# A change to a kernel

A Trainium2 kernel in Tile. Each change is traced through the code before it is run; then its result is given, and at the end why.

## The inputs

From the reference program:

~~~python
D_MODEL = 1024
BATCH = 1
SEQ = 512
DEPTH = 1
DEC_BATCH = 8
DEC_SEQ = 8
PAST_LEN = 2048
PAGE_SIZE = 128
BRANCH_W = D_MODEL // 2
N_BRANCH = 3
RET_HEADS = 4
RET_DV = BRANCH_W // RET_HEADS
RET_DK = RET_DV // 2
RET_W = RET_HEADS * RET_DV
RET_CHUNK = 128
ATT_HEADS = 8
ATT_KV_HEADS = 2
ATT_DH = BRANCH_W // ATT_HEADS
WINDOW = 128
CONV_DIM = BRANCH_W
CONV_W = 3
D_FF = 4 * D_MODEL
D_PLE = 256
EPS = 1e-6
IN_SPLITS = (RET_HEADS * RET_DK, RET_HEADS * RET_DK, RET_W, RET_W,
             ATT_HEADS * ATT_DH, ATT_KV_HEADS * ATT_DH, ATT_KV_HEADS * ATT_DH,
             CONV_DIM, CONV_DIM, CONV_DIM, N_BRANCH * D_MODEL)
N_IN = sum(IN_SPLITS)
kernel_name = 'hybrid_retention_swa_shortconv_decoder_step'
_drawn_inputs = setup_inputs
def setup_inputs(seed: int = 0) -> dict:
    key = jax.random.key(seed)
    ks = jax.random.split(key, 24)
    f32 = jnp.float32
    win = min(WINDOW, PAST_LEN)
    def nrm(k, shape, scale):
        return jax.random.normal(k, shape, f32) * scale
    def gain(k):
        return 1.0 + 0.05 * jax.random.normal(k, (DEPTH, D_MODEL), f32)
    return {
        'x_prompt': nrm(ks[0], (BATCH, SEQ, D_MODEL), 1.0),
        'x_sample': nrm(ks[1], (DEC_BATCH, DEC_SEQ, D_MODEL), 1.0),
        'p_prompt': nrm(ks[2], (DEPTH, BATCH, SEQ, D_PLE), 1.0),
        'p_sample': nrm(ks[3], (DEPTH, DEC_BATCH, DEC_SEQ, D_PLE), 1.0),
        'state_ret': nrm(ks[4], (DEPTH, DEC_BATCH, RET_HEADS, RET_DK, RET_DV), 1.0),
        'cache_win_k': nrm(ks[5], (DEPTH, DEC_BATCH, win, ATT_KV_HEADS, ATT_DH), 1.0),
        'cache_win_v': nrm(ks[6], (DEPTH, DEC_BATCH, win, ATT_KV_HEADS, ATT_DH), 1.0),
        'state_conv': nrm(ks[7], (DEPTH, DEC_BATCH, CONV_W - 1, CONV_DIM), 1.0),
        'g_mix_pre': gain(ks[8]),
        'w_in': nrm(ks[9], (DEPTH, D_MODEL, N_IN), D_MODEL ** -0.5),
        'conv_w': nrm(ks[10], (DEPTH, CONV_W, CONV_DIM), CONV_W ** -0.5),
        'attn_sinks': nrm(ks[11], (DEPTH, ATT_HEADS), 0.5),
        'w_branch': nrm(ks[12], (DEPTH, N_BRANCH, BRANCH_W, D_MODEL), BRANCH_W ** -0.5),
        'w_out': nrm(ks[13], (DEPTH, D_MODEL, D_MODEL), D_MODEL ** -0.5),
        'g_mix_post': gain(ks[14]),
        'g_ffn_pre': gain(ks[15]),
        'w_ff1': nrm(ks[16], (DEPTH, D_MODEL, D_FF), D_MODEL ** -0.5),
        'w_ff2': nrm(ks[17], (DEPTH, D_FF, D_MODEL), D_FF ** -0.5),
        'g_ffn_post': gain(ks[18]),
        'g_ple': gain(ks[19]),
        'w_ple_gate': nrm(ks[20], (DEPTH, D_MODEL, D_MODEL), D_MODEL ** -0.5),
        'w_ple_proj': nrm(ks[21], (DEPTH, D_PLE, D_MODEL), D_PLE ** -0.5),
    }
def setup_inputs(seed=0):
    import zlib
    import numpy as np
    out = dict(_drawn_inputs(seed))
    spreads = {}
    factors = {'attn_sinks': 4.232, 'g_ple': 23.482}
    for name, (base, spread) in spreads.items():
        noise = np.random.default_rng([zlib.crc32(name.encode()), seed]).standard_normal(out[name].shape)
        drawn = base * np.exp(spread * noise) if base else spread * noise
        out[name] = __import__('jax').numpy.asarray(drawn.astype(out[name].dtype))
    for name, factor in factors.items():
        out[name] = (out[name] * factor).astype(out[name].dtype)
    return out
~~~

## The kernel

This version passes the check below. Parts that the changes do not touch are left out, as marked.

~~~python
from contextlib import ExitStack
import concourse.bass as bass
import concourse.tile as tile
from concourse import mybir
from concourse._compat import with_exitstack
F32 = mybir.dt.float32
F32R = mybir.dt.float32r
AF = mybir.ActivationFunctionType
ALU = mybir.AluOpType
AX = mybir.AxisListType
P = 128
SKEW = 4
WARM = 10
T = 576
H = 288
NP = 512
EPS = 1e-6
SLOPES = [2.0 ** (-(h + 1)) for h in range(8)]
C_IDENT, C_DMASK, C_QDEC, C_KDEC, C_CDEC, C_DMS, C_QDS, C_KDS, C_DIST, C_ATTS, C_END = (
    0, 128, 640, 1152, 1156, 1158, 1414, 1446, 1478, 1734, 2118)
S_G, S_CW, S_SC, S_SINK, S_SINKS, S_END = 0, 40, 52, 116, 124, 125
def panels():
    out = []
    def cols(name, ms):
        for m in ms:
            out.append([(name, k, m) for k in range(8)])
# ... lines 27 to 56 left out
def decoder_step(ctx: ExitStack, tc: tile.TileContext, xT, pT, W, consts, smalls, s0q, s0t, ckT, cv,
                 yT, o_rp, o_rs, o_akT, o_avT, o_ck, o_cv, o_conv):
    nc = tc.nc
    V, A, G, PE = nc.vector, nc.scalar, nc.gpsimd, nc.tensor
    cpool = ctx.enter_context(tc.tile_pool(name="cpool", bufs=1))
    big = ctx.enter_context(tc.tile_pool(name="big", bufs=15))
    wst = ctx.enter_context(tc.tile_pool(name="wst", bufs=2))
    spill = ctx.enter_context(tc.tile_pool(name="spill", bufs=1, space=bass.MemoryType.DRAM))
    whi = ctx.enter_context(tc.tile_pool(name="whi", bufs=3))
    wlo = ctx.enter_context(tc.tile_pool(name="wlo", bufs=3))
    tmp = ctx.enter_context(tc.tile_pool(name="tmp", bufs=5))
    hlf = ctx.enter_context(tc.tile_pool(name="hlf", bufs=3))
    sml = ctx.enter_context(tc.tile_pool(name="sml", bufs=3))
    mixer = ctx.enter_context(ExitStack())
    mpool = mixer.enter_context(tc.tile_pool(name="mpool", bufs=1))
    bgt = mixer.enter_context(tc.tile_pool(name="bgt", bufs=5))
    psum = ctx.enter_context(tc.tile_pool(name="psum", bufs=8, space=bass.MemoryType.PSUM))
    uid = [0]
    def nm(s):
        uid[0] += 1
        return f"{s}{uid[0]}"
    def bigt(dt=F32, s="big"):
        return big.tile([P, 4, T], dt, tag="big", name=nm(s))
    def tmpt(dt=F32):
        return tmp.tile([P, T], dt, tag="tmp", name=nm("tmp"))
    def bgtile(dt=F32):
        return bgt.tile([P, 512], dt, tag="bgt", name=nm("bgt"))
    def bank(s="ps"):
        return psum.tile([P, 512], F32, tag="ps", name=nm(s))
    def halft():
        return hlf.tile([P, H], F32, tag="hlf", name=nm("hlf"))
    class Act8:
        def __init__(self, dt=F32, s="a8", n=2):
            self.t = [bigt(dt, s) for _ in range(n)]
        def __call__(self, k):
            return self.t[k // 4][:, k % 4, :]
# ... lines 93 to 96 left out
    def prep(j, pieces=1, pool=None):
        if j >= len(plan) or j in wprep:
            return
        if pool is None:
            st = wst.tile([P, 8, P], F32, tag="wst", name=nm("wst"))
        else:
            st = pool.tile([P, 8, P], F32, tag="big", name=nm("wst"))
        ph, pl = wpools[nprep[0] % len(wpools)]
        nprep[0] += 1
        hi = ph.tile([P, 8, P], F32R, tag="whi", name=nm("whi"))
        lo = pl.tile([P, 8, P], F32R, tag="wlo", name=nm("wlo"))
# ... lines 108 to 116 left out
    def wtile():
        ph, pl = wpools[nprep[0] % len(wpools)]
        nprep[0] += 1
        return (ph.tile([P, 8, P], F32R, tag="whi", name=nm("whi")), pl.tile([P, 8, P], F32R, tag="wlo", name=nm("wlo")))
    rawpools = [wst]
    nraw = [0]
    def rawtile():
        pool = rawpools[nraw[0] % len(rawpools)]
        nraw[0] += 1
        return pool.tile([P, 8, P], F32, tag="wst", name=nm("wst"))
    def whalves(raw, n=8):
        hi, lo = wtile()
        A.copy(out=hi[:, :n, :], in_=raw[:, :n, :])
        V.tensor_tensor(out=lo[:, :n, :], in0=raw[:, :n, :], in1=hi[:, :n, :].bitcast(F32), op=ALU.subtract)
        return hi, lo
    def load(dst, src):
        nc.sync.dma_start(out=dst.rearrange("p k m -> p (k m)"), in_=src)
    class Pair:
        def __init__(self, j):
            self.w = {}
            self.gen = self.prep(j)
        def prep(self, j):
            Q = 4 * P
# ... lines 140 to 161 left out
    def prep_pairs(js):
        for j in js:
            q = Pair(j)
            groups.append(q)
            yield from q.gen
    def product(bank, w, x, start):
        (hi, lo), s = w
        for j in range(4):
            xh, xl = x(j)
            for i, (lhs, rhs) in enumerate(((hi, xh), (hi, xl), (lo, xh))):
                PE.matmul(bank[:, :H], lhsT=lhs[:, s + j, :], rhs=rhs, start=start and j == 0 and i == 0,
                          stop=j == 3 and i == 2, skip_group_check=True)
    class Operands:
        def __init__(self, xh, xl):
            self.xh, self.xl = xh, xl
            self.s = []
        def make(self, src, j):
# ... lines 179 to 181 left out
            t = stmp.tile([P, 4, H], F32, tag="stmp", name=nm("stmp"))
# ... lines 183 to 191 left out
        def __call__(self, name):
            if name in ("a11", "a12", "a22"):
                k0, h = 4 * (name[2] == "2"), HS[name[1] == "2"]
                return lambda j: (self.xh(k0 + j)[:, h], self.xl(k0 + j)[:, h])
            i = ("s1", "s2", "s3", "x3").index(name)
            return lambda j: (self.s[j][0][:, i, :], self.s[j][1][:, i, :])
# ... lines 198 to 234 left out
    def need(j):
        for _ in prep(j):
            pass
    def nextw(ahead=2):
        j = pos[0]
        for q in range(j, j + ahead + 1):
            need(q)
        pos[0] += 1
        return wprep.pop(j)
    bg = []
    def pump(n=1):
        for _ in range(n):
            while bg:
                try:
                    next(bg[0])
                    break
                except StopIteration:
                    bg.pop(0)
    def drain():
        while bg:
            pump()
    HS = (slice(0, H), slice(H, T))
    def mm(w, kw, ps, xh, xl, first, last):
        hi, lo = w
        for lhs, rhs, s, e in ((hi, xh, first, False), (hi, xl, False, False), (lo, xh, False, last)):
            for i, p in enumerate(ps):
                if p is not None:
                    PE.matmul(p[:, :H], lhsT=lhs[:, kw, :], rhs=rhs[:, HS[i]], start=s, stop=e)
    def unit(w, xh, xl, kws, ks, half=None):
        ps = [bank("pm") if half in (None, i) else None for i in range(2)]
        n = len(ks)
        for q in range(n):
            mm(w, kws[q], ps, xh(ks[q]), xl(ks[q]), q == 0, q == n - 1)
            if q % 4 == 3:
                pump()
        return ps
    def kgroup(ws, xh, xl, half=None):
        ps = [[bank("pm") if half in (None, i) else None for i in range(2)] for _ in ws]
        for k in range(8):
            for w, p in zip(ws, ps):
                mm(w, k, p, xh(k), xl(k), k == 0, k == 7)
        return ps
    ones_d = cpool.tile([P, P], F32, name="ones_d")
    V.memset(ones_d, 1.0 / 1024.0)
    ones_h = mpool.tile([P, P], F32, name="ones_h")
    V.memset(ones_h, 1.0 / 128.0)
    mhalf = cpool.tile([P, 18], F32, name="mhalf")
    V.memset(mhalf, -0.5)
    A.activation(mhalf[:, 17:], mhalf[:, 17:], AF.Copy)
    warm = bank("warm")
    for _ in range(WARM):
        PE.matmul(warm[:, :P], lhsT=ones_d, rhs=ones_d, start=True, stop=True)
    sm = cpool.tile([P, S_END], F32, name="sm")
    A.dma_start(out=sm, in_=smalls)
    X = Act8(F32, "x")
    cst = mpool.tile([P, C_END], F32, name="cst")
    ident = cst[:, C_IDENT:C_IDENT + P]
    def gain(i, k):
        return sm[:, S_G + 8 * i + k:S_G + 8 * i + k + 1]
    def rsqrt(v, w, out, c=1.0):
        nb = w // 32
# ... lines 296 to 298 left out
        a = sml.tile([P, 18], F32, tag="rs_a", name=nm("rs_a"))
        b = sml.tile([P, 18], F32, tag="rs_b", name=nm("rs_b"))
        d = sml.tile([P, 18], F32, tag="rs_d", name=nm("rs_d"))
        a, b, d = a[:, :nb], b[:, :nb], d[:, :nb]
        V.tensor_scalar(a, tv[:, :, 0], EPS, None, op0=ALU.add)
        G.tensor_tensor(out=b, in0=a, in1=mhalf[:, :nb], op=ALU.pow)
        V.scalar_tensor_tensor(d, b, -0.5 * c, b, op0=ALU.mult, op1=ALU.mult)
        V.tensor_tensor(out=d, in0=d, in1=a, op=ALU.mult)
        t2 = tmpt()
        t2v = t2[:, :w].rearrange("p (b q) -> p b q", q=32)
        V.scalar_tensor_tensor(t2v, d.unsqueeze(2).to_broadcast([P, nb, 32]), 1.5 * c,
                               b.unsqueeze(2).to_broadcast([P, nb, 32]), op0=ALU.add, op1=ALU.mult)
        V.transpose(out, t2[:, :w])
    def stats(sq_sum, rb, i):
        p = bank("pb")
        PE.matmul(p[:, :H], lhsT=ones_d, rhs=sq_sum[:, HS[i]], start=True, stop=True)
        rsqrt(p[:, :H], H, rb[:, HS[i]])
    def sqsum(src, k, acc):
        if k == 0:
            A.activation(acc, src, AF.Square)
        else:
            s = tmpt()
            A.activation(s, src, AF.Square)
            V.tensor_tensor(out=acc, in0=acc, in1=s, op=ALU.add)
    def split_gain(src, gi, k, hi, lo):
        A.activation(hi, src, AF.Copy, scale=gain(gi, k))
        V.scalar_tensor_tensor(lo, src, gain(gi, k), hi.bitcast(F32), op0=ALU.mult, op1=ALU.subtract)
    def split(src, hi, lo):
        A.copy(out=hi, in_=src)
        V.tensor_tensor(out=lo, in0=src, in1=hi.bitcast(F32), op=ALU.subtract)
    def times_r(out, ps, r):
        for i in range(2):
            V.tensor_tensor(out=out[:, HS[i]], in0=ps[i][:, :H], in1=r[:, HS[i]], op=ALU.mult)
    ident_k = list(range(8))
    XH, XL = Act8(F32R, "xh"), Act8(F32R, "xl")
    ss = cpool.tile([P, T], F32, tag="ss", name="ss1")
    rb = cpool.tile([P, T], F32, tag="rb", name="rb1")
    with tc.high_priority():
# ... lines 337 to 346 left out
        for _ in prep(2, 1, big):
            pass
    ps_first = kgroup([wprep.pop(0), wprep.pop(1)], XH, XL)
    pos[0] = 2
    for k in range(8):
        sqsum(X(k), k, ss)
    def later(fs):
        for f, a in fs:
            yield
            f(*a)
    raw = []
    for ps in ps_first:
        z = tmpt()
        for i in range(2):
            A.copy(out=z[:, HS[i]], in_=ps[i][:, :H])
        raw.append(z)
    bg.append(later([(stats, (ss, rb, 0)), (stats, (ss, rb, 1))]))
    pump()
    ps_first = [unit(nextw(), XH, XL, ident_k, ident_k)]
    drain()
    nc.sync.dma_start(out=cst, in_=consts)
    def z_unit():
        if ps_first:
            return ps_first.pop(0)
        return unit(nextw(), XH, XL, ident_k, ident_k)
    rq = bigt(F32, "rq")
    rk = bigt(F32, "rk")
    rv = bigt(F32, "rv")
    rg = bigt(F32, "rg")
    G.memset(rq, 0.0)
    for t in range(2):
        for hh in range(2):
            r = slice(64 * hh, 64 * hh + 64)
            V.tensor_tensor(out=rq[r, 2 * t + hh, :], in0=raw[t][r, :], in1=rb[r, :], op=ALU.mult)
    for t in range(2):
        times_r(rk[:, t, :], z_unit(), rb)
    for t in range(4):
        times_r(rv[:, t, :], z_unit(), rb)
    for t in range(4):
        z = tmpt()
        times_r(z, z_unit(), rb)
        th = tmpt()
        A.activation(th, z, AF.Tanh, scale=0.5)
        V.scalar_tensor_tensor(rg[:, t, :], th, 1.0, z, op0=ALU.add, op1=ALU.mult)
    RH, RL = bigt(F32R, "rh"), bigt(F32R, "rl")
    def ret_out(po, w, c0):
        ov = po[:, :4 * w]
        sq = bgtile()
        A.activation(sq[:, :4 * w], ov, AF.Square)
        yield
        yield
        pn = bank("pb")
        PE.matmul(pn[:, :4 * w], lhsT=ones_h, rhs=sq[:, :4 * w], start=True, stop=True)
        rs = bgtile()
        rsqrt(pn[:, :4 * w], 4 * w, rs[:, :4 * w], 0.5)
        t1 = bgtile()
        t1v = t1[:, :4 * w].rearrange("p (h i) -> p h i", h=4)
        V.tensor_tensor(out=t1v, in0=ov.rearrange("p (h i) -> p h i", h=4), in1=rg[:, :, c0:c0 + w], op=ALU.mult)
        V.tensor_tensor(out=t1[:, :4 * w], in0=t1[:, :4 * w], in1=rs[:, :4 * w], op=ALU.mult)
        split(t1v, RH[:, :, c0:c0 + w], RL[:, :, c0:c0 + w])
    def hrow(h):
        return slice(64 * (h % 2), 64 * (h % 2) + 64)
    def ret_gen():
        vt = big.tile([P, 4, T], F32, tag="big", name="vt")
        state = None
        for c in range(4):
            cs = slice(128 * c, 128 * c + 128)
            pv = bank("pb")
            for h in range(4):
                PE.transpose(pv[:, 128 * h:128 * h + 128], rv[:, h, cs], ident)
            vc = vt[:, c, :512]
            A.copy(out=vc, in_=pv)
            pst = bank("pb")
            for h in range(4):
                PE.matmul(pst[:, 128 * h:128 * h + 128], lhsT=rk[:, h // 2, cs], rhs=rq[:, h, cs],
                          start=True, stop=True)
            st = bgtile()
            V.tensor_tensor(out=st, in0=pst, in1=cst[:, C_DMASK:C_DMASK + 512], op=ALU.mult)
            pk = bank("pb")
            for hp in range(2):
                PE.transpose(pk[:, 128 * hp:128 * hp + 128], rk[:, hp, cs], ident)
            kd = bgtile()
            V.tensor_tensor(out=kd[:, :256].rearrange("p (h d) -> p h d", h=4),
                            in0=pk[:, :256].rearrange("p (h d) -> p h d", h=4),
                            in1=cst[:, C_KDEC:C_KDEC + 4].unsqueeze(2).to_broadcast([P, 4, 64]), op=ALU.mult)
            if c:
                qd = bgtile().rearrange("p (h i) -> p h i", h=4)
                V.tensor_tensor(out=qd, in0=rq[:, :, cs],
                                in1=cst[:, C_QDEC:C_QDEC + 512].rearrange("p (h i) -> p h i", h=4), op=ALU.mult)
            yield
            yield
            po = bank("pb")
            for h in range(4):
                o = po[:, 128 * h:128 * h + 128]
                PE.matmul(o, lhsT=vc[:, 128 * h:128 * h + 128], rhs=st[:, 128 * h:128 * h + 128], start=True, stop=c == 0)
                if c:
                    PE.matmul(o, lhsT=state[:, h // 2, :], rhs=qd[:, h, :], start=False, stop=True)
            yield
            yield
            pu = bank("pb")
            for h in range(4):
                PE.matmul(pu[hrow(h), 128 * (h // 2):128 * (h // 2) + 128], lhsT=kd[:, 64 * h:64 * h + 64],
                          rhs=vc[:, 128 * h:128 * h + 128], start=True, stop=True)
            new = mpool.tile([P, 2, P], F32, tag="rstate", name=nm("rstate"), bufs=2)
            if c == 0:
                A.copy(out=new, in_=pu[:, :256].rearrange("p (h e) -> p h e", h=2))
            else:
                for hp in range(2):
                    V.scalar_tensor_tensor(new[:, hp, :], state[:, hp, :], cst[:, C_CDEC + hp:C_CDEC + hp + 1],
                                           pu[:, 128 * hp:128 * hp + 128], op0=ALU.mult, op1=ALU.add)
            state = new
            yield from ret_out(po, 128, 128 * c)
            yield
            yield
        G.dma_start(out=o_rp, in_=state)
        ts = slice(NP, T)
        pv = bank("pb")
        for h in range(4):
            PE.transpose(pv[:64, 128 * h:128 * h + 128], rv[:, h, ts], ident)
        vs = bgtile()
        A.copy(out=vs[:64, :], in_=pv[:64, :])
        pst = bank("pb")
        for h in range(4):
            PE.matmul(pst[:64, 64 * h:64 * h + 64], lhsT=rk[:, h // 2, ts], rhs=rq[:, h, ts],
                      start=True, stop=True)
        st = bgtile()
        V.tensor_tensor(out=st[:64, :256], in0=pst[:64, :256], in1=cst[:64, C_DMS:C_DMS + 256], op=ALU.mult)
        qbd = st[:, 256:].rearrange("p (h b g i) -> p h b g i", h=2, b=8, g=2)
        for h in range(4):
            V.tensor_tensor(out=qbd[:, h // 2, :, h % 2, :], in0=rq[:, h, ts].rearrange("p (b i) -> p b i", b=8),
                            in1=cst[:, C_QDS + 8 * h:C_QDS + 8 * h + 8].unsqueeze(1).to_broadcast([P, 8, 8]),
                            op=ALU.mult)
        yield
        yield
        pk = bank("pb")
        for hp in range(2):
            PE.transpose(pk[:64, 128 * hp:128 * hp + 128], rk[:, hp, ts], ident)
        ks = bgtile()
        A.copy(out=ks[:64, :256], in_=pk[:64, :256])
        po = bank("pb")
        for h in range(4):
            PE.matmul(po[:, 64 * h:64 * h + 64], lhsT=vs[:64, 128 * h:128 * h + 128], rhs=st[:64, 64 * h:64 * h + 64],
                      start=h == 0, stop=False, skip_group_check=True)
        yield
        yield
        pov = po[:, :256].rearrange("p (h b i) -> p h b i", h=4, b=8)
        for hp in range(2):
            for q in range(2):
                s0 = bgtile()
                nc.sync.dma_start(out=s0, in_=s0q[:, hp, 4 * q:4 * q + 4, :].rearrange("p b e -> p (b e)"))
                for b in range(4):
                    PE.matmul(pov[:, 2 * hp:2 * hp + 2, 4 * q + b, :], lhsT=s0[:, 128 * b:128 * b + 128],
                              rhs=qbd[:, hp, 4 * q + b, :, :], start=False, stop=True, skip_group_check=True)
                yield
                yield
        yield from ret_out(po, 64, NP)
        yield
        yield
        for h in range(4):
            kx = bgtile()
            V.tensor_tensor(out=kx[:64, :].rearrange("p (b d) -> p b d", b=8),
                            in0=ks[:64, 64 * h:64 * h + 64].unsqueeze(1).to_broadcast([64, 8, 64]),
                            in1=cst[:64, C_KDS + 8 * h:C_KDS + 8 * h + 8].unsqueeze(2).to_broadcast([64, 8, 64]),
                            op=ALU.mult)
            s0 = bgtile()
            nc.sync.dma_start(out=s0, in_=s0t[:, h, :])
            yield
            yield
            pu = bank("pb")
            PE.matmul(pu, lhsT=vs[:64, 128 * h:128 * h + 128], rhs=kx[:64, :], start=True, stop=True)
            cd = float((1.0 - 2.0 ** (-5.0 - h)) ** 8)
            V.scalar_tensor_tensor(s0, s0, cd, pu, op0=ALU.mult, op1=ALU.add)
            G.dma_start(out=o_rs[:, h, :], in_=s0)
    bg.append(ret_gen())
    CH, CL = bigt(F32R, "ch"), bigt(F32R, "cl")
    co = mpool.tile([P, 4, 18], F32, name="co")
    def conv_tile(t):
        def tap(j):
            return sm[:, S_CW + 3 * t + j:S_CW + 3 * t + j + 1]
        cc = tmpt()
        times_r(cc, z_unit(), rb)
        u = mpool.tile([P, 594], F32, tag="ubuf", name=nm("ubuf"), bufs=1)
        us = u[:, 514:].rearrange("p (b j) -> p b j", j=10)
        G.memset(u[:, 0:2], 0.0)
        G.tensor_copy(out=us[:, :, 0:2], in_=sm[:, S_SC + 16 * t:S_SC + 16 * t + 16].rearrange("p (b j) -> p b j", j=2))
        z = tmpt()
        times_r(z, z_unit(), rb)
        V.tensor_tensor(out=u[:, 2:514], in0=z[:, :NP], in1=cc[:, :NP], op=ALU.mult)
        V.tensor_tensor(out=us[:, :, 2:10], in0=z[:, NP:].rearrange("p (b j) -> p b j", j=8),
# ... lines 536 to 542 left out
        G.tensor_copy(out=co[:, t, 0:2], in_=u[:, 512:514])
        G.tensor_copy(out=co[:, t, 2:18].rearrange("p (b j) -> p b j", j=2), in_=us[:, :, 8:10])
        cb = tmpt()
        times_r(cb, z_unit(), rb)
        V.tensor_tensor(out=y, in0=y, in1=cb, op=ALU.mult)
        split(y, CH[:, t, :], CL[:, t, :])
    for t in range(4):
        conv_tile(t)
    G.dma_start(out=o_conv, in_=co)
    def grow(g):
        return slice(64 * g, 64 * g + 64)
    def softmax(sv, nh, sink):
        mx = mpool.tile([P, 8], F32, tag="mx", name=nm("mx"), bufs=3)[:, :nh]
        nmx = mpool.tile([P, 8], F32, tag="nmx", name=nm("nmx"), bufs=3)[:, :nh]
        den = mpool.tile([P, 8], F32, tag="den", name=nm("den"), bufs=3)[:, :nh]
        es = mpool.tile([P, 8], F32, tag="es", name=nm("es"), bufs=3)[:, :nh]
        V.tensor_reduce(out=mx, in_=sv, axis=AX.X, op=ALU.max)
        V.tensor_tensor(out=mx, in0=mx, in1=sink, op=ALU.max)
# ... lines 561 to 563 left out
        V.tensor_tensor(out=es, in0=sink, in1=nmx, op=ALU.add)
        A.activation(es, es, AF.Exp)
        V.tensor_tensor(out=den, in0=den, in1=es, op=ALU.add)
# ... lines 567 to 569 left out
    def att_inputs():
        akv = bigt(F32, "akv")
        ak, av = akv[:, 0, :], akv[:, 1, :]
        avt = akv[:, 2:4, :].rearrange("p a b -> p (a b)")
        aq = bigt(F32, "aq")
        times_r(ak, z_unit(), rb)
        G.dma_start(out=o_akT, in_=ak[:, 384:])
        times_r(av, z_unit(), rb)
        G.dma_start(out=o_avT, in_=av[:, 384:])
        for t in range(4):
            ps = z_unit()
            for i in range(2):
                V.scalar_tensor_tensor(aq[:, t, HS[i]], ps[i][:, :H], 0.125, rb[:, HS[i]], op0=ALU.mult, op1=ALU.mult)
        return ak, av, avt, aq
    def att_gen(ak, av, avt, aq):
        AH, AL = ahl
        for q in range(2):
            pv = bank("pb")
            cs = range(4) if q == 0 else range(4, 5)
            for i, c in enumerate(cs):
                w = 128 if c < 4 else 64
                PE.transpose(pv[:w, 128 * i:128 * i + 128], av[:, 128 * c:128 * c + w], ident)
            if q == 0:
                A.copy(out=avt[:, :512], in_=pv)
            else:
                A.copy(out=avt[:64, 512:640], in_=pv[:64, :128])
        sink = sm[:, S_SINK:S_SINK + 8]
        def scores(n):
            w = 128 if n == 0 else 256
            k0 = max(0, 128 * (n - 1))
            s = bigt(F32, "s").rearrange("p a b -> p (a b)")[:, :8 * w].rearrange("p (h k) -> p h k", h=8)
            dist = cst[:, C_DIST + 256 - w:C_DIST + 256]
            for t in range(0, 4, 2):
                p = [bank("pb") for g in range(2)]
                for i in range(2):
                    for g in range(2):
                        PE.matmul(p[g][:, i * w:i * w + w], lhsT=aq[grow(g), t + i, 128 * n:128 * n + 128],
                                  rhs=ak[grow(g), k0:k0 + w], start=True, stop=True)
                for i in range(2):
                    for g in range(2):
                        h = 4 * g + t + i
                        V.scalar_tensor_tensor(s[:, h, :], dist, -SLOPES[h], p[g][:, i * w:i * w + w],
                                               op0=ALU.mult, op1=ALU.add)
                yield
            softmax(s, 8, sink)
            return s
        def values(n, s):
            nk = 1 if n == 0 else 2
            po = bank("pb")
            todo = []
            def product():
                kh, g, sb = todo.pop(0)
                chunk = n - nk + 1 + kh
                PE.matmul(po[grow(g), :], lhsT=avt[:, 128 * chunk + 64 * g:128 * chunk + 64 * g + 64], rhs=sb,
                          start=kh == 0, stop=kh == nk - 1)
            for kh in range(nk):
                for g in range(2):
                    pt = bank("pb")
                    for t in range(4):
                        PE.transpose(pt[:, 128 * t:128 * t + 128], s[:, 4 * g + t, 128 * kh:128 * kh + 128], ident)
                    sb = bgtile()
                    A.copy(out=sb, in_=pt)
                    if todo:
                        product()
                    todo.append((kh, g, sb))
                    yield
            product()
            pv = po.rearrange("p (t q) -> p t q", t=4)
            cs = slice(128 * n, 128 * n + 128)
            split(pv, AH[:, :, cs], AL[:, :, cs])
        ckv = bigt(F32, "ckv").rearrange("p a b -> p (a b)")[:, :2048]
        ck = ckv[:, :1024].rearrange("p (b s) -> p b s", b=8)
        cvv = ckv[:, 1024:].rearrange("p (b s) -> p b s", b=8)
        nc.sync.dma_start(out=ck, in_=ckT)
        nc.sync.dma_start(out=cvv, in_=cv)
        aqs = avt[:, 640:896]
        V.tensor_copy(out=aqs.rearrange("p (b t i) -> p t b i", b=8, t=4),
                      in_=aq[:, :, NP:].rearrange("p t (b i) -> p t b i", b=8))
        yield
        sq = [bgtile()[:, :384].rearrange("p (n k) -> p n k", n=2) for _ in range(2)]
        for q in range(2):
            p = bank("pb")
            for n in (2 * q, 2 * q + 1):
                c0 = 192 * (n % 2)
                for j in range(4):
                    b, g = 2 * n + j // 2, j % 2
                    lhs = aqs[grow(g), 32 * b:32 * b + 32]
                    PE.matmul(p[32 * j:32 * j + 32, c0:c0 + 128], lhsT=lhs, rhs=ck[grow(g), b, :], start=True, stop=True,
                              tile_position=(64 * g, 32 * j))
                for j in range(4):
                    b, g = 2 * n + j // 2, j % 2
                    lhs = aqs[grow(g), 32 * b:32 * b + 32]
                    PE.matmul(p[32 * j:32 * j + 32, c0 + 128:c0 + 192], lhsT=lhs, rhs=ak[grow(g), NP:], start=True,
                              stop=True, tile_position=(64 * g, 32 * j))
            pq = p[:, :384].rearrange("p (n k) -> p n k", n=2)
            V.tensor_tensor(out=sq[q][:, :, :128], in0=pq[:, :, :128],
                            in1=cst[:, C_ATTS:C_ATTS + 128].unsqueeze(1).to_broadcast([P, 2, 128]), op=ALU.add)
            V.tensor_tensor(out=sq[q][:, :, 128:], in0=pq[:, :, 128:],
                            in1=cst[:, C_ATTS + 128 + 128 * q:C_ATTS + 256 + 128 * q].rearrange("p (n k) -> p n k", n=2),
                            op=ALU.add)
            softmax(sq[q], 2, sm[:, S_SINKS:S_SINKS + 1].to_broadcast([P, 2]))
            yield
        yield
        pt = bank("pb")
        for n in range(4):
            PE.transpose(pt[:, 128 * n:128 * n + 128], sq[n // 2][:, n % 2, :128], ident)
        sc = bgtile()
        A.copy(out=sc, in_=pt)
        pt = bank("pb")
        for n in range(4):
            PE.transpose(pt[:64, 128 * n:128 * n + 128], sq[n // 2][:, n % 2, 128:], ident)
        sn = bgtile()
        A.copy(out=sn[:64, :], in_=pt[:64, :])
        yield
        po = bank("pb")
        snv = sn.rearrange("p (n b g c) -> p n b g c", n=4, b=2, g=2)
        for g in range(2):
            PE.matmul(po[grow(g), :256].rearrange("p (a c) -> p a c", a=8), lhsT=avt[:64, 512 + 64 * g:576 + 64 * g],
                      rhs=snv[:64, :, :, g, :].rearrange("p n b c -> p (n b) c"),
                      start=True, stop=False, skip_group_check=True)
        for b in range(8):
            for g in range(2):
                c0 = 128 * (b // 2) + 64 * (b % 2) + 32 * g
                PE.matmul(po[grow(g), 32 * b:32 * b + 32], lhsT=cvv[:, b, 64 * g:64 * g + 64], rhs=sc[:, c0:c0 + 32],
                          start=False, stop=True, skip_group_check=True)
        pv = po[:, :256].rearrange("p (b t i) -> p t b i", b=8, t=4)
        y = bgtile()
        yv = y[:, :256].rearrange("p (t b i) -> p t b i", t=4, b=8)
        A.copy(out=yv, in_=pv)
        y4 = y[:, :256].rearrange("p (t c) -> p t c", t=4)
        split(y4, AH[:, :, NP:], AL[:, :, NP:])
        G.dma_start(out=o_ck, in_=ck[:, :, 8:])
        G.dma_start(out=o_cv, in_=cvv[8:, :, :])
# ... lines 703 to 711 left out
    for n, name in enumerate(("conv", "ret", "att")):
        if n == 1:
            att_in = att_inputs()
            drain()
            ahl = bh_bl["att"] = bigt(F32R, "ah"), bigt(F32R, "al")
            bg.append(att_gen(*att_in))
        if n == 2:
            drain()
            MH, ML = Act8(F32R, "mh"), Act8(F32R, "ml")
        bh, bl = bh_bl[name]
        wb = None
        for m in range(8):
            gps = unit(nextw(), XH, XL, ident_k, ident_k)
            z = tmpt()
            times_r(z, gps, rb)
            A.activation(z, z, AF.Tanh, scale=0.5)
            if m % 2 == 0:
# ... lines 729 to 739 left out
    xhi = ctx.enter_context(tc.tile_pool(name="xhi", bufs=2))
    xlo = ctx.enter_context(tc.tile_pool(name="xlo", bufs=2))
    xst = ctx.enter_context(tc.tile_pool(name="xst", bufs=2))
    stmp = ctx.enter_context(tc.tile_pool(name="stmp", bufs=1))
# ... lines 744 to 749 left out
    def pp_inputs():
        php = bigt(F32R, "php")
        PH, PL = php[:, 0:2, :], php[:, 2:4, :]
        for k in range(2):
            t = tmpt()
            nc.sync.dma_start(out=t, in_=pT[:, k, :])
            A.activation(PH[:, k, :], t, AF.Copy, scale=0.5)
            V.scalar_tensor_tensor(PL[:, k, :], t, 0.5, PH[:, k, :].bitcast(F32), op0=ALU.mult, op1=ALU.subtract)
        return PH, PL
    def pp_unit(w, m, pp, PH, PL):
        ps = unit(w, lambda k: PH[:, k, :], lambda k: PL[:, k, :], [2 * m, 2 * m + 1], range(2))
        for i in range(2):
            A.copy(out=pp[:, m, HS[i]], in_=ps[i][:, :H])
    def addsq(ssx, src, i, first):
        if first:
            A.activation(ssx[:, HS[i]], src, AF.Square)
        else:
            t = halft()
            A.activation(t, src, AF.Square)
            V.tensor_tensor(out=ssx[:, HS[i]], in0=ssx[:, HS[i]], in1=t, op=ALU.add)
    def handover(hin, lin, evac, src, gn, tag, nxt):
        php = pp_inputs()
        pp = bigt(F32, "pp")
        pps.append(pp)
        XH, XL = Act8(F32R, "xh" + tag), Act8(F32R, "xl" + tag)
        ra = cpool.tile([P, T], F32, tag="rb", name="ra" + tag)
        rn = cpool.tile([P, T], F32, tag="rn", name="rn" + tag)
        ssn = cpool.tile([P, T], F32, tag="ssn", name="ssn" + tag)
        def residual(i, ks):
            with tc.high_priority():
                for k in ks:
                    h, t = HS[i], halft()
                    V.tensor_tensor(out=t, in0=src(k)[:, h], in1=ra[:, h], op=ALU.mult)
                    V.tensor_tensor(out=X1(k)[:, h], in0=X1(k)[:, h], in1=t, op=ALU.add)
                    split_gain(X1(k)[:, h], gn, k, XH(k)[:, h], XL(k)[:, h])
        def squares(i):
            for k in range(8):
                addsq(ssn, X1(k)[:, HS[i]], i, k == 0)
# ... lines 788 to 806 left out
        w, pa, pb = [], [], []
        for q in range(SKEW):
            w.append(nextw(2 if q < 2 else 0))
            residual(1, (2 * q, 2 * q + 1))
            pa.append(unit(w[q], XH, XL, ident_k, ident_k, 0))
            if q == 2:
                squares(0)
# ... lines 814 to 816 left out
        for q in range(SKEW):
            pb.append(unit(w[q], XH, XL, ident_k, ident_k, 1))
            if q == 1:
                stats(ssn, rn, 0)
# ... lines 821 to 823 left out
        need(pos[0] + 1)
        bg.append(later([(stats, (ssn, rn, 1))]))
        pump()
        p4 = unit(nextw(), XH, XL, ident_k, ident_k)
        for q in range(SKEW):
            nxt(q, pb[q], rn, 1)
        for i in range(2):
            nxt(SKEW, p4, rn, i)
        return XH, XL, rn
    mix = Act8(F32, "mix")
    def evac_mix(m, ps, half=None):
        for i in range(2):
            if half in (None, i):
                A.activation(mix(m)[:, HS[i]], ps[i][:, :H], AF.Copy, scale=gain(1, m))
                addsq(evac_mix.ss, ps[i][:, :H], i, m == 0)
    evac_mix.ss = cpool.tile([P, T], F32, tag="ss", name="ss2")
# ... lines 840 to 842 left out
    def evac_f(m, ps, half=None, c=3):
        for i in range(2):
            if half in (None, i):
                fm = f(m)[:, HS[i]]
                if c == 0:
                    A.copy(out=fm, in_=ps[i][:, :H])
                else:
                    V.tensor_tensor(out=fm, in0=fm, in1=ps[i][:, :H], op=ALU.add)
                if c == 3:
                    addsq(evac_f.ss, fm, i, m == 0)
                    A.activation(fm, fm, AF.Copy, scale=gain(3, m))
    evac_f.ss = cpool.tile([P, T], F32, tag="ss", name="ss4")
    def evac_a(m, ps, r, half=None):
        h = slice(0, T) if half is None else HS[half]
        t = tmpt()
        for i in range(2):
            if half in (None, i):
                V.scalar_tensor_tensor(t[:, HS[i]], ps[i][:, :H], 0.0, r[:, HS[i]], op0=ALU.max, op1=ALU.mult)
        A.activation(fhl[0](m)[:, h], t[:, h], AF.Square)
        V.tensor_tensor(out=t[:, h], in0=t[:, h], in1=t[:, h], op=ALU.mult)
        V.tensor_tensor(out=fhl[1](m)[:, h], in0=t[:, h], in1=fhl[0](m)[:, h].bitcast(F32), op=ALU.subtract)
    def evac_y(m, ps, r, i):
        z = halft()
        V.tensor_tensor(out=z, in0=ps[i][:, :H], in1=r[:, HS[i]], op=ALU.mult)
        A.activation(z, z, AF.Tanh, scale=0.5)
        V.scalar_tensor_tensor(z, z, 1.0, pps[m // 4][:, m % 4, HS[i]], op0=ALU.add, op1=ALU.mult)
        V.tensor_tensor(out=X1(m)[:, HS[i]], in0=X1(m)[:, HS[i]], in1=z, op=ALU.add)
        nc.sync.dma_start(out=yT[:, m, HS[i]], in_=X1(m)[:, HS[i]])
    ts = {}
    def done_a(q, which):
        m, i = q.n + 4 * (which[2] == "2"), int(which[1]) - 1
        first = (q.n, m) not in ts
        t = ts.setdefault((q.n, m), tmpt() if first else None)
        h = t[:, HS[i]]
        if i == 0:
            src = (q.a if m < 4 else q.b)[:, :H]
        else:
# ... lines 880 to 883 left out
            src = h
        V.scalar_tensor_tensor(h, src, 0.0, rb[:, HS[i]], op0=ALU.max, op1=ALU.mult)
        if not first:
            del ts[(q.n, m)]
            A.activation(fhl[0](m), t, AF.Square)
            A.activation(t, t, AF.Square)
            V.tensor_tensor(out=fhl[1](m), in0=t, in1=fhl[0](m).bitcast(F32), op=ALU.subtract)
    dx = spill.tile([P, 8, T], F32, name="dx")
    dpp = spill.tile([P, 4, T], F32, name="dpp")
    def gained(k, out):
        A.activation(out, X1(k), AF.Copy, scale=gain(2, k))
# ... lines 895 to 897 left out
    for c in range(4):
        if c == 0:
            XH, XL, rb = handover(MH, ML, evac_mix, mix, 2, "2", evac_a)
            G.dma_start(out=dpp, in_=pps[0])
            ops = Operands(XH, XL)
            for m in range(SKEW + 1, 8):
                evac_a(m, unit(nextw(), XH, XL, ident_k, ident_k), rb)
                ops.make(gained, m - SKEW - 1)
        else:
# ... lines 907 to 913 left out
        for m in range(8 if c < 3 else 8 - SKEW):
# ... lines 915 to 922 left out
            if c == 3 and m == 0:
                X1 = Act8(F32, "x1")
                pps[0] = bigt(F32, "pp")
                for k in range(2):
                    nc.sync.dma_start(out=X1.t[k], in_=dx[:, 4 * k:4 * k + 4, :])
                nc.sync.dma_start(out=pps[0], in_=dpp)
    XH, XL, rb = handover(*fhl, evac_f, f, 4, "3", evac_y)
    for m in range(SKEW + 1, 8):
        if m == 7:
            w = nextw()
            ps = [unit(w, XH, XL, ident_k, ident_k, i)[i] for i in range(2)]
        else:
            ps = unit(nextw(), XH, XL, ident_k, ident_k)
        for i in range(2):
            evac_y(m, ps, rb, i)
def _constants():
    import numpy as np
    c = np.zeros((P, C_END), np.float64)
    lg = np.log1p(-np.exp2(-5.0 - np.arange(4)))
    i = np.arange(128)
    c[:, C_IDENT:C_IDENT + P] = np.eye(P)
    diff = i[None, :] - i[:, None]
    for h in range(4):
        c[:, C_DMASK + 128 * h:C_DMASK + 128 * h + 128] = np.where(diff >= 0, np.exp(lg[h] * np.maximum(diff, 0)), 0) / 8
        r = slice(64 * (h % 2), 64 * (h % 2) + 64)
        c[:, C_QDEC + 128 * h:C_QDEC + 128 * h + 128] = np.exp(lg[h] * (i + 1.0))
        c[:, C_KDEC + h] = np.exp(lg[h] * (127.0 - i)) / 8
        c[r, C_CDEC + h // 2] = np.exp(lg[h] * 128)
        j = np.arange(64)
        same = (j[:, None] // 8 == j[None, :] // 8) & (j[None, :] >= j[:, None])
        c[:64, C_DMS + 64 * h:C_DMS + 64 * h + 64] = np.where(
            same, np.exp(lg[h] * np.maximum(j[None, :] - j[:, None], 0)), 0) / 8
        c[:, C_QDS + 8 * h:C_QDS + 8 * h + 8] = np.exp(lg[h] * (np.arange(8) + 1.0))
        c[:64, C_KDS + 8 * h:C_KDS + 8 * h + 8] = np.where(
            j[:, None] // 8 == np.arange(8)[None, :], np.exp(lg[h] * (7.0 - j % 8))[:, None], 0) / 8
    dist = 128 + i[:, None] - np.arange(256)[None, :]
    c[:, C_DIST:C_DIST + 256] = np.where((dist >= 0) & (dist < 128), dist, 1e32)
    for p in range(P):
        j, t, q = p // 32, (p % 32) // 8, p % 8
        slope = SLOPES[4 * (j % 2) + t]
        for n in range(4):
            b = 2 * n + j // 2
            o = C_ATTS + 128 + 64 * n
            dc = 128 + q - i
            c[p, C_ATTS:C_ATTS + 128] = np.where(dc < 128, -slope * dc, -1e30)
            k = np.arange(64)
            dn = q - k % 8
            c[p, o:o + 64] = np.where((k // 8 == b) & (dn >= 0), -slope * dn, -1e30)
    return c.astype(np.float32)
_OUTS = [("yT", (P, 8, T)), ("o_rp", (P, 2, P)), ("o_rs", (P, 4, 512)), ("o_akT", (P, 192)), ("o_avT", (P, 192)),
         ("o_ck", (P, 8, 120)), ("o_cv", (120, 8, P)), ("o_conv", (P, 4, 18))]
def kernel(x_prompt, x_sample, p_prompt, p_sample, state_ret, cache_win_k, cache_win_v, state_conv,
# ... lines 975 to 980 left out
    def feature_major(xp, xs):
        x = np.concatenate([a(xp).reshape(NP, -1), a(xs).reshape(T - NP, -1)], axis=0)
        return np.ascontiguousarray(x.T.reshape(-1, P, T).transpose(1, 0, 2))
    w = a(w_in)[0]
    heads = [64 * (4 * g + t) + d for t in range(4) for g in range(2) for d in range(64)]
    wb = a(w_branch)[0]
    mats = {
        "rq": w[:, 0:256], "rk": w[:, 256:512], "rv": w[:, 512:1024], "rg": w[:, 1024:1536],
        "aq": w[:, 1536:2048][:, heads], "ak": w[:, 2048:2176], "av": w[:, 2176:2304],
        "cb": w[:, 2304:2816], "cc": w[:, 2816:3328], "ch": w[:, 3328:3840],
# ... lines 991 to 995 left out
    W = np.empty((len(plan), P, 8, P), np.float32)
    for j, tiles in enumerate(plan):
# ... lines 998 to 1018 left out
    arrays = {n: np.ascontiguousarray(v) for n, v in arrays.items()}
    nc = _bacc.Bacc("TRN2", target_bir_lowering=False, num_devices=1, dynamic_dma_scratch_size=2048)
    args = [nc.dram_tensor("in_" + n, v.shape, F32, kind="ExternalInput").ap() for n, v in arrays.items()]
    args += [nc.dram_tensor("out_" + n, s, F32, kind="ExternalOutput").ap() for n, s in _OUTS]
# ... lines 1023 to 1028 left out
    for new, old in ((o["o_akT"], o["o_ck"].transpose(1, 2, 0)), (o["o_avT"], o["o_cv"].transpose(1, 0, 2))):
        new = new.T
        win.append((new[:128].reshape(1, 1, 128, 2, 64),
                    np.concatenate([old, new[128:].reshape(8, 8, P)], axis=1).reshape(1, 8, 128, 2, 64)))
    conv = o["o_conv"]
# ... lines 1034 to 1037 left out
    outs = (y[:NP].reshape(1, NP, 1024), y[NP:].reshape(8, 8, 1024), ret_p, win[0][0], win[1][0], conv_p,
            ret_s, win[0][1], win[1][1], conv_s)
    return tuple(np.ascontiguousarray(v) for v in outs)
~~~

## The check

Each version is built for the chip and then run in the instruction-level simulator with its race detector on. The run must end, and the outputs must be finite and agree with the reference within bounds. A version can fail by a data race, a semaphore race, a deadlock, NaN or inf, wrong values, a read of memory that it has not written, or a refusal by the build. The simulator fills memory that was never written with NaN and refuses most reads of bytes that still belong to an earlier tile. Tile gives a tile its slot at its first write; tiles of one tag take their slots in the order in which the code first writes them, while other ready work may be reordered; a deadlock over slots is found when the kernel is built. The race detector takes semaphore waits and drains, with what follows from them, as order. Queue order serves between TensorE's matmuls and transposes, except in the row-tile case below; on another engine it does not order a compute instruction's write after an earlier compute instruction's read, whatever the distance. It also counts as data races, when nothing orders them, two engines on one PSUM bank and 32-partition quadrant, reads included; two matmuls from different row tiles of one tiling mode into one bank and quadrant; and two Pool instructions in which different Q7 cores both read or both write the same 16 partitions, the cores being counted from each operand's start partition. A wait on an engine's compute instruction covers its earlier compute instructions. Most reads of SBUF or PSUM bytes last written under another tensor's name are refused, padding included.

## Change 1, to the kernel above

~~~diff
--- before.py
+++ after.py
@@ -369,15 +369,12 @@
         if ps_first:
             return ps_first.pop(0)
         return unit(nextw(), XH, XL, ident_k, ident_k)
-    rq = bigt(F32, "rq")
-    rk = bigt(F32, "rk")
+    rqk = bigt(F32, "rqk")
+    rq, rk = rqk[:, :2, :], rqk[:, 2:, :]
     rv = bigt(F32, "rv")
     rg = bigt(F32, "rg")
-    G.memset(rq, 0.0)
     for t in range(2):
-        for hh in range(2):
-            r = slice(64 * hh, 64 * hh + 64)
-            V.tensor_tensor(out=rq[r, 2 * t + hh, :], in0=raw[t][r, :], in1=rb[r, :], op=ALU.mult)
+        V.tensor_tensor(out=rq[:, t, :], in0=raw[t], in1=rb, op=ALU.mult)
     for t in range(2):
         times_r(rk[:, t, :], z_unit(), rb)
     for t in range(4):
@@ -406,6 +403,8 @@
         split(t1v, RH[:, :, c0:c0 + w], RL[:, :, c0:c0 + w])
     def hrow(h):
         return slice(64 * (h % 2), 64 * (h % 2) + 64)
+    def odd(a, q):
+        return a.rearrange("p (t q i) -> p t q i", t=2, q=2)[:, :, q, :]
     def ret_gen():
         vt = big.tile([P, 4, T], F32, tag="big", name="vt")
         state = None
@@ -416,12 +415,14 @@
                 PE.transpose(pv[:, 128 * h:128 * h + 128], rv[:, h, cs], ident)
             vc = vt[:, c, :512]
             A.copy(out=vc, in_=pv)
-            pst = bank("pb")
+            pst = [bank("pb") for _ in range(2)]
             for h in range(4):
-                PE.matmul(pst[:, 128 * h:128 * h + 128], lhsT=rk[:, h // 2, cs], rhs=rq[:, h, cs],
-                          start=True, stop=True)
+                PE.matmul(pst[h % 2][:, 128 * (h // 2):128 * (h // 2) + 128], lhsT=rk[hrow(h), h // 2, cs],
+                          rhs=rq[hrow(h), h // 2, cs], start=True, stop=True)
             st = bgtile()
-            V.tensor_tensor(out=st, in0=pst, in1=cst[:, C_DMASK:C_DMASK + 512], op=ALU.mult)
+            for q in range(2):
+                V.tensor_tensor(out=odd(st, q), in0=pst[q][:, :256].rearrange("p (t i) -> p t i", t=2),
+                                in1=odd(cst[:, C_DMASK:C_DMASK + 512], q), op=ALU.mult)
             pk = bank("pb")
             for hp in range(2):
                 PE.transpose(pk[:, 128 * hp:128 * hp + 128], rk[:, hp, cs], ident)
@@ -430,9 +431,11 @@
                             in0=pk[:, :256].rearrange("p (h d) -> p h d", h=4),
                             in1=cst[:, C_KDEC:C_KDEC + 4].unsqueeze(2).to_broadcast([P, 4, 64]), op=ALU.mult)
             if c:
-                qd = bgtile().rearrange("p (h i) -> p h i", h=4)
-                V.tensor_tensor(out=qd, in0=rq[:, :, cs],
-                                in1=cst[:, C_QDEC:C_QDEC + 512].rearrange("p (h i) -> p h i", h=4), op=ALU.mult)
+                qd = bgtile()
+                G.memset(qd, 0.0)
+                for h in range(2):
+                    V.tensor_tensor(out=odd(qd, h)[hrow(h)], in0=rq[hrow(h), :, cs],
+                                    in1=cst[hrow(h), C_QDEC:C_QDEC + 256].rearrange("p (t i) -> p t i", t=2), op=ALU.mult)
             yield
             yield
             po = bank("pb")
@@ -440,7 +443,7 @@
                 o = po[:, 128 * h:128 * h + 128]
                 PE.matmul(o, lhsT=vc[:, 128 * h:128 * h + 128], rhs=st[:, 128 * h:128 * h + 128], start=True, stop=c == 0)
                 if c:
-                    PE.matmul(o, lhsT=state[:, h // 2, :], rhs=qd[:, h, :], start=False, stop=True)
+                    PE.matmul(o, lhsT=state[:, h // 2, :], rhs=qd[:, 128 * h:128 * h + 128], start=False, stop=True)
             yield
             yield
             pu = bank("pb")
@@ -465,16 +468,20 @@
             PE.transpose(pv[:64, 128 * h:128 * h + 128], rv[:, h, ts], ident)
         vs = bgtile()
         A.copy(out=vs[:64, :], in_=pv[:64, :])
-        pst = bank("pb")
+        pst = [bank("pb") for _ in range(2)]
         for h in range(4):
-            PE.matmul(pst[:64, 64 * h:64 * h + 64], lhsT=rk[:, h // 2, ts], rhs=rq[:, h, ts],
-                      start=True, stop=True)
+            PE.matmul(pst[h % 2][:64, 64 * (h // 2):64 * (h // 2) + 64], lhsT=rk[hrow(h), h // 2, ts],
+                      rhs=rq[hrow(h), h // 2, ts], start=True, stop=True)
         st = bgtile()
-        V.tensor_tensor(out=st[:64, :256], in0=pst[:64, :256], in1=cst[:64, C_DMS:C_DMS + 256], op=ALU.mult)
+        for q in range(2):
+            V.tensor_tensor(out=odd(st[:64, :256], q), in0=pst[q][:64, :128].rearrange("p (t i) -> p t i", t=2),
+                            in1=odd(cst[:64, C_DMS:C_DMS + 256], q), op=ALU.mult)
         qbd = st[:, 256:].rearrange("p (h b g i) -> p h b g i", h=2, b=8, g=2)
+        G.memset(st[:, 256:], 0.0)
         for h in range(4):
-            V.tensor_tensor(out=qbd[:, h // 2, :, h % 2, :], in0=rq[:, h, ts].rearrange("p (b i) -> p b i", b=8),
-                            in1=cst[:, C_QDS + 8 * h:C_QDS + 8 * h + 8].unsqueeze(1).to_broadcast([P, 8, 8]),
+            V.tensor_tensor(out=qbd[hrow(h), h // 2, :, h % 2, :],
+                            in0=rq[hrow(h), h // 2, ts].rearrange("p (b i) -> p b i", b=8),
+                            in1=cst[hrow(h), C_QDS + 8 * h:C_QDS + 8 * h + 8].unsqueeze(1).to_broadcast([64, 8, 8]),
                             op=ALU.mult)
         yield
         yield
@@ -616,24 +623,21 @@
         def values(n, s):
             nk = 1 if n == 0 else 2
             po = bank("pb")
-            todo = []
-            def product():
-                kh, g, sb = todo.pop(0)
+            def products(kh, sb):
                 chunk = n - nk + 1 + kh
-                PE.matmul(po[grow(g), :], lhsT=avt[:, 128 * chunk + 64 * g:128 * chunk + 64 * g + 64], rhs=sb,
-                          start=kh == 0, stop=kh == nk - 1)
+                for g in range(2):
+                    PE.matmul(po[grow(g), :], lhsT=avt[:, 128 * chunk + 64 * g:128 * chunk + 64 * g + 64], rhs=sb[g],
+                              start=kh == 0, stop=kh == nk - 1)
             for kh in range(nk):
+                sb = []
                 for g in range(2):
                     pt = bank("pb")
                     for t in range(4):
                         PE.transpose(pt[:, 128 * t:128 * t + 128], s[:, 4 * g + t, 128 * kh:128 * kh + 128], ident)
-                    sb = bgtile()
-                    A.copy(out=sb, in_=pt)
-                    if todo:
-                        product()
-                    todo.append((kh, g, sb))
+                    sb.append(bgtile())
+                    A.copy(out=sb[g], in_=pt)
                     yield
-            product()
+                products(kh, sb)
             pv = po.rearrange("p (t q) -> p t q", t=4)
             cs = slice(128 * n, 128 * n + 128)
             split(pv, AH[:, :, cs], AL[:, :, cs])
@@ -945,7 +949,7 @@
     for h in range(4):
         c[:, C_DMASK + 128 * h:C_DMASK + 128 * h + 128] = np.where(diff >= 0, np.exp(lg[h] * np.maximum(diff, 0)), 0) / 8
         r = slice(64 * (h % 2), 64 * (h % 2) + 64)
-        c[:, C_QDEC + 128 * h:C_QDEC + 128 * h + 128] = np.exp(lg[h] * (i + 1.0))
+        c[r, C_QDEC + 128 * (h // 2):C_QDEC + 128 * (h // 2) + 128] = np.exp(lg[h] * (i + 1.0))
         c[:, C_KDEC + h] = np.exp(lg[h] * (127.0 - i)) / 8
         c[r, C_CDEC + h // 2] = np.exp(lg[h] * 128)
         j = np.arange(64)
~~~

### Trace

1. The diff, in order.
- a. `rq` and `rk` become views of one `big` tile `rqk` [128,4,576]; the `rq` memset goes; `rq[:, t, :]` is written on all 128 partitions.
- b. New view `odd(a, q)`, split `(t q i)` with t=2, q=2.
- c. Prompt scores: `pst` is two banks, K=64 matmuls on `hrow(h)`, two mask multiplies into `st`.
- d. `qd` (tag `bgt`): a GpSimd memset, then two 64-partition VectorE writes.
- e. The `po` matmul reads `qd` as flat columns.
- f. Sample scores: two banks; a memset of `st[:, 256:]`; `qbd` written on 64 partitions per head.
- g. `values`: both products of a `kh` are issued after its two copies.
- h. `C_QDEC` is repacked into 256 columns by partition half.

2. Hunk a: does the new `rq` hold the same numbers? Before, `rq[r, 2t+hh, :]` held rows r of `raw[t]*rb` and zeros elsewhere. Now column block t holds head 2t on rows 0-63 and head 2t+1 on rows 64-127, so head h is `rq[hrow(h), h // 2]`. Blocks 0,1 are written by the `raw` loop, blocks 2,3 by `times_r(rk[:, t, :], ...)`, all under the name `rqk` and before `ret_gen` is appended. Both SBUF inputs start at partition 0. One `big` tile fewer is live, which can only ease the 15 slots.

3. Hunk c, values. Before, `rk[:, h//2, cs]` was contracted over 128 rows against a zero-padded `rq`, so only rows `hrow(h)` contributed; the K=64 form sums those same rows. Placement:
- h=0: bank 0, columns 0:128, rows 0-63.
- h=1: bank 1, columns 0:128, rows 64-127.
- h=2: bank 0, columns 128:256, rows 0-63.
- h=3: bank 1, columns 128:256, rows 64-127.

`odd(st, q)` on 512 columns has i=128, block (t,q) at 256t+128q = 128(2t+q), the place of head 2t+q. `pst[q]` block t is the head with h%2=q, h//2=t. The `C_DMASK` view uses the same split. Only the written columns 0:256 are read, and all 512 columns of `st` are covered. The layout read by `rhs=st[:, 128*h:...]` is unchanged.

4. Hunk c, do two row tiles share a bank? The Trainium skill, PSUM — Partial Sum Buffer, states that different row tiles may not write one bank together. `pst[h % 2]` gives row tile 0 bank 0 and row tile 64 bank 1, two live tiles. lhsT and rhs start at the same partition, 0 or 64, as the tile position demands. Each matmul has `start=True, stop=True`; h=2 clears the bank's bits but leaves the data of h=0, and nothing accumulates. The multiply takes one PSUM input.

5. PSUM slots: can the extra bank deadlock the 8-slot tag? `pump()` runs inside `unit` at q=3 and q=7, where the main stream has 2 open banks. In the first segment of a chunk, `pv` is released by `A.copy`, `pst[0]`, `pst[1]` by the multiplies, `pk` by the `kd` multiply, all before the `yield`. The previous chunk's `po` was last read in `ret_out` before the segment. At most 2 + `pv` + 2 `pst` + `pk` = 6 of 8 slots are needed, and no new bank lives across a yield. The readers of `pst` and `pk` need `bgt` slots, counted in step 7.

6. Hunks d, e, h. For c=0 `qd` is not made. For c=1..3 the loop variable is the parity: h=0 writes rows 0-63 of columns 0:128 and 256:384 (heads 0, 2); h=1 writes rows 64-127 of columns 128:256 and 384:512 (heads 1, 3). `in0=rq[hrow(h), :, cs]` is [64,2,128], block t being head 2t+h. The constant: head H goes to rows `64*(H%2)`, columns `128*(H//2)`; the read `cst[hrow(h), C_QDEC:C_QDEC+256]` block t gives rows of parity h, so H = 2t+h, decay `exp(lg[H]*(i+1))`. They agree. The remaining halves come from `G.memset(qd, 0.0)`, and they are needed: `state[:, h//2, :]` holds head pair rows (written as `pu[hrow(h), 128*(h//2):...]`), and the K=128 product must cancel the other head. Both SBUF inputs start at 0, or both at 64. The memset and the VectorE writes overlap in bytes of one tile on two engines, a write-after-write that Tile orders by semaphore. `qd[:, 128h:128h+128]` is the old `qd[:, h, :]`.

7. `bgt` slots, 5 of them. A chunk makes `st`, `kd`, `qd`, then `sq`, `rs`, `t1`, the same count as before. First writes in code order: `st` (q=0 multiply), `kd`, `qd` (now the memset). The memset needs a slot only; the earlier tiles of the tag (`sq`, `rs`, `t1` of the previous chunk) are released by ScalarE, TensorE and VectorE work plus the GpSimd `pow` in `rsqrt`, all earlier in code than the memset. With three old tiles plus `st`, `kd`, the sixth waits on `sq`, whose last reader is the `pn` matmul, already issued and independent of `qd`. No cycle forms.

8. GpSimd neighbours of the two memsets: the `pow` (writes `rs_b`), `G.memset(u[:, 0:2])`, the `G.tensor_copy` lines on `u` and `co`, and the DMA triggers. The printed compute operands all start at partition 0 over 128 partitions, as do `qd` and `st[:, 256:]`, so each 16-partition group stays with the same Q7 core, and the memsets write tiles those neighbours do not touch. Lines 536-542 of `conv_tile` are left out. Both memset targets are SBUF, legal for GpSimd. The removed memset of `rq` carried only waits for `rq`'s own writers.

9. Hunk f. `ts` is 64 tokens, M=64. h=0 goes to bank 0 columns 0:64, h=1 bank 1 0:64, h=2 bank 0 64:128, h=3 bank 1 64:128; one row tile per bank again. `odd(st[:64, :256], q)` has i=64, block at 64(2t+q), matching `C_DMS + 64*h` and the later `rhs=st[:64, 64*h:64*h+64]`. `in0` reads `[:64, :128]`, all written. For `qbd`, head h writes [64,8,8] at rows `hrow(h)`, pair h//2, g=h%2; h=3 is rows 64-127, pair 1, g=1. `C_QDS` is filled on all partitions (`c[:, C_QDS + 8*h:...]`), so rows 64-127 carry the values. The matmul reads `qbd[:, hp, 4q+b, :, :]` on 128 rows; the off halves are the zeros of `G.memset(st[:, 256:], 0.0)`, written under `st`'s name. That reproduces the old product with padded `rq`.

10. Hunk g. Old order for nk=2: products (0,0), (0,1), (1,0), (1,1), each lagging one copy. New order is the same four, so `po` sees: g=0 `start` on partitions 0-63, g=1 `start` on 64-127, then two accumulations. The same skill page says `first_mm` clears bits only on the quadrants written, so g=1 leaves g=0's group intact. All four have K=128, one row tile. `sb[g]` exists at its use, since `append` precedes `A.copy(out=sb[g])`. Two `sb` tiles are live at most per `kh`, as before, and the number of yields is nk*2 in both. For n=0, chunk = 0; for n=3, chunks 2 and 3, within `avt[:, :512]`. The caller of `values` (lines 703-711) is left out; the signature is unchanged.

11. Weighing. Every layout matches its constant and reader, the zero padding is restored at both places that contract over 128 rows, and slot counts stay within 8 banks and 5 `bgt` tiles. The riskiest new access is the K=64 score matmuls from row tiles 0 and 64, closed by `pst[h % 2]`, which keeps one row tile per bank. A residual chance lies in a slot ordering or a Pool pairing involving omitted lines. The version is expected to pass.

Verdict before the run: it passes the check (chance of passing: 85 in 100).

### Result

The version passed the check. It also gave the right result on a Trainium2 chip.

## Why change 1 passed

A near version failed with a data race:

~~~text
PsumBankConflict: PSUM bank conflict (core 0): PE WRITE(pb175_1381) and the earlier PE WRITE(pb175_1381) both use PSUM bank 4, partitions 0-31, and nothing orders them: the earlier instruction is PE instruction #883 and engine PE is only synchronized with PE instructions through #833. PSUM collision: two Tensor Engine matmuls from different row tiles (stationary operands at SBUF partitions 0 and 64, tiling mode 64x128) write the same PSUM bank quadrant (partitions 0-127 and 0-127) without ordering. The PE array runs different row tiles of one tiling mode concurrently; on trn2 this is NRT error 1004 (PSUM_COLLISION) at 4 or more fp32 columns per matmul and silently wrong sums at 1-2 columns.
[cut]
~~~

From that version to this one:

~~~diff
--- before.py
+++ after.py
@@ -432,7 +432,9 @@
                             in1=cst[:, C_KDEC:C_KDEC + 4].unsqueeze(2).to_broadcast([P, 4, 64]), op=ALU.mult)
             if c:
-                qd = bgtile()[:, :256].rearrange("p (t i) -> p t i", t=2)
-                V.tensor_tensor(out=qd, in0=rq[:, :, cs],
-                                in1=cst[:, C_QDEC:C_QDEC + 256].rearrange("p (t i) -> p t i", t=2), op=ALU.mult)
+                qd = bgtile()
+                G.memset(qd, 0.0)
+                for h in range(2):
+                    V.tensor_tensor(out=odd(qd, h)[hrow(h)], in0=rq[hrow(h), :, cs],
+                                    in1=cst[hrow(h), C_QDEC:C_QDEC + 256].rearrange("p (t i) -> p t i", t=2), op=ALU.mult)
             yield
             yield
@@ -442,5 +444,5 @@
                 PE.matmul(o, lhsT=vc[:, 128 * h:128 * h + 128], rhs=st[:, 128 * h:128 * h + 128], start=True, stop=c == 0)
                 if c:
-                    PE.matmul(o, lhsT=state[hrow(h), h // 2, :], rhs=qd[hrow(h), h // 2, :], start=False, stop=True)
+                    PE.matmul(o, lhsT=state[:, h // 2, :], rhs=qd[:, 128 * h:128 * h + 128], start=False, stop=True)
             yield
             yield
~~~

The dense `rq` puts even heads on partitions 0-63 and odd heads on 64-127, so any matmul whose operands are sliced by `hrow(h)` runs as a row tile at 0 or 64. The rule comes from the Trainium skill, PSUM — Partial Sum Buffer, and the message agrees with it: matmuls from different row tiles of one tiling mode must not write one bank and quadrant without ordering.

The near version accumulated the state term with `lhsT=state[hrow(h), h // 2, :], rhs=qd[hrow(h), h // 2, :]`. These are 64-row operands starting at 0 for h=0,2 and at 64 for h=1,3. All write the single bank `po` on partitions 0-127. This fits the message's "partitions 0 and 64, tiling mode 64x128", and both writes are on one tile, `pb175_1381`. That tile is `po`: the two versions differ only in `qd` and in this product, and this product writes `po`.

This version keeps that product at 128 rows with `lhsT=state[:, h // 2, :], rhs=qd[:, 128 * h:128 * h + 128]`. Every matmul into `po` then starts at partition 0, and TensorE queue order suffices, as in the original kernel with its zero-padded `rq`. `G.memset(qd, 0.0)` supplies the zeros that cancel the other head of the pair, and `odd(qd, h)[hrow(h)]` fills the live halves.

The score matmuls do use 64-row tiles, and `pst[h % 2]` gives each row tile its own bank. The result was also right on a Trainium2 chip.

The trace in hindsight. The forecast was right. Step 4 applied the row-tile rule to `pst[h % 2]`. Step 6 showed that the zeros in `qd` are needed for the 128-row product, but argued only values, start partitions of the VectorE inputs and the order of the writes to `qd`. It never tested the matmuls into the `po` of `ret_gen` against the row-tile rule, which is where the near version failed.

The pass settles the doubts on slots (steps 5 and 7) and on GpSimd pairings (step 8). Step 8 rested partly on left-out lines of `conv_tile`, step 10 on the left-out caller of `values`, and step 7 on `rsqrt`, which is partly left out.

To carry over. When zero padding is removed from an operand and matmuls switch to 64-partition slices, list every matmul that writes each PSUM bank with its operands' start partition. Slices at 0 and 64 of one tiling mode that would write one bank and quadrant need separate banks or quadrants, or a wait or an explicit drain between them, or operands that all start at one partition, as when the product stays at 128 rows with the zeros rewritten.
